# A change to a kernel

A Trainium2 kernel in Tile. Each change is traced through the code before it is run; then its result is given, and at the end why.

## The inputs

From the reference program:

~~~python
D_MODEL = 1024
BATCH = 1
SEQ = 2048
DEPTH = 1
CTX_LEN = 256
GRID_W = 64
N_MIXERS = 4
BRANCH_W = D_MODEL // 2
MIX_W = N_MIXERS * BRANCH_W
HEAD_DIM = 64
N_HEADS_A = BRANCH_W // HEAD_DIM
A_CONV = 4
RG_C = 8.0
B_CONV = 3
C_CONV = 31
POOL_WINDOWS = (2, 4, 8, 16)
POOL_GROUP = BRANCH_W // len(POOL_WINDOWS)
N_IN_SLOTS = 11
IN_W = N_IN_SLOTS * BRANCH_W
RMS_EPS = 1e-6
LN_EPS = 1e-5
kernel_name = "hybrid_parallel_group_flow_backbone"
_drawn_inputs = setup_inputs
def setup_inputs(seed: int = 0) -> dict:
    key = jax.random.key(seed)
    ks = jax.random.split(key, 26)
    f32 = jnp.float32
    nrm = lambda k, shape, s: jax.random.normal(k, shape, f32) * s
    u = jax.random.uniform(ks[12], (DEPTH, 2, BRANCH_W), f32, minval=0.9, maxval=0.999)
    pa = u ** (1.0 / RG_C)
    a_lam = jnp.log(pa) - jnp.log1p(-pa)
    return {
        "x": nrm(ks[0], (BATCH, SEQ, D_MODEL), 1.0),
        "c": nrm(ks[1], (BATCH, D_MODEL), 1.0),
        "ctx": nrm(ks[2], (BATCH, CTX_LEN, D_MODEL), 1.0),
        "c_ctx": nrm(ks[3], (D_MODEL,), 1.0),
        "mod_w": nrm(ks[4], (DEPTH, D_MODEL, 3 * D_MODEL), 0.5 * D_MODEL ** -0.5),
        "mod_b": nrm(ks[5], (DEPTH, 3 * D_MODEL), 0.02),
        "norm_g": 1.0 + nrm(ks[6], (DEPTH, D_MODEL), 0.05),
        "w_in": nrm(ks[7], (DEPTH, D_MODEL, IN_W), D_MODEL ** -0.5),
        "w_out": nrm(ks[8], (DEPTH, MIX_W, D_MODEL), MIX_W ** -0.5),
        "a_conv": nrm(ks[9], (DEPTH, 2, A_CONV, BRANCH_W), A_CONV ** -0.5),
        "a_wr": nrm(ks[10], (DEPTH, 2, N_HEADS_A, HEAD_DIM, HEAD_DIM), HEAD_DIM ** -0.5),
        "a_br": nrm(ks[11], (DEPTH, 2, BRANCH_W), 0.1),
        "a_wi": nrm(ks[13], (DEPTH, 2, N_HEADS_A, HEAD_DIM, HEAD_DIM), HEAD_DIM ** -0.5),
        "a_bi": nrm(ks[14], (DEPTH, 2, BRANCH_W), 0.1),
        "a_lam": a_lam,
        "b_conv": nrm(ks[15], (DEPTH, B_CONV, BRANCH_W), B_CONV ** -0.5),
        "c_conv": nrm(ks[16], (DEPTH, C_CONV, BRANCH_W), C_CONV ** -0.5),
        "c_ln_g": 1.0 + nrm(ks[17], (DEPTH, BRANCH_W), 0.05),
        "c_ln_b": nrm(ks[18], (DEPTH, BRANCH_W), 0.02),
        "c_pw": nrm(ks[19], (DEPTH, BRANCH_W, BRANCH_W), BRANCH_W ** -0.5),
        "c_pw_b": nrm(ks[20], (DEPTH, BRANCH_W), 0.02),
        "d_w": nrm(ks[21], (DEPTH, len(POOL_WINDOWS), POOL_GROUP, POOL_GROUP), POOL_GROUP ** -0.5),
        "d_b": nrm(ks[22], (DEPTH, len(POOL_WINDOWS), POOL_GROUP), 0.02),
        "d_scale": 1.0 + nrm(ks[23], (DEPTH, BRANCH_W), 0.1),
        "final_g": 1.0 + nrm(ks[24], (D_MODEL,), 0.05),
    }
def setup_inputs(seed=0):
    import zlib
    import numpy as np
    out = dict(_drawn_inputs(seed))
    spreads = {}
    factors = {'ctx': 200.0,
     'a_br': 8.0,
     'a_bi': 5.6,
     'c_ln_g': 22.802,
     'c_ln_b': 55.519,
     'c_pw_b': 41.663,
     'd_b': 8.0,
     'd_scale': 6.321,
     'c_ctx': 2.73}
    for name, (base, spread) in spreads.items():
        noise = np.random.default_rng([zlib.crc32(name.encode()), seed]).standard_normal(out[name].shape)
        drawn = base * np.exp(spread * noise) if base else spread * noise
        out[name] = __import__('jax').numpy.asarray(drawn.astype(out[name].dtype))
    for name, factor in factors.items():
        out[name] = (out[name] * factor).astype(out[name].dtype)
    return out
~~~

## The kernel

This version passes the check below.

~~~python
from contextlib import ExitStack
import concourse.bass as bass
import concourse.tile as tile
from concourse import mybir
from concourse.masks import make_identity
from concourse._compat import with_exitstack
F32 = mybir.dt.float32
F32R = mybir.dt.float32r
AF = mybir.ActivationFunctionType
ALU = mybir.AluOpType
MUL, ADD, SUB = ALU.mult, ALU.add, ALU.subtract
P = 128
T = 2048
D = 1024
TC = 256
W = 512
NK = D // P
NQ = W // P
NB = T // 512
GW = 64
GR = T // GW
WINS = (2, 4, 8, 16)
RG_C = 8.0
RMS_EPS = 1e-6
LN_EPS = 1e-5
R_C, R_CK, R_MODB, R_NG, R_ACONV, R_BR, R_BI, R_LAM, R_BCONV, R_CCONV = 0, 2, 4, 10, 12, 20, 22, 24, 26, 29
R_LNG, R_LNB, R_PWB, R_DB, R_DSC, R_ALL = 60, 61, 62, 63, 64, 65
R_EARLY = 12
URGENT = 1000000
JOBS = (
    "X0 Y0 c0 G6 B0 G1 G5 A0 D1 b0 G3 G0 C1 B1 A1 G7 G2 C2 c1 c2 G4 A2 C3 b1 B2 D0 D2 c3 A3 d0 D3 B3 a0 "
    "F2 d1 F0 a1 b2 F3 F1 a2 b3 d2"
)
VA, ZA, BB, BC, BV, ZB, CA, CG, ZC, DV, ZD = range(11)
@with_exitstack
def flow_backbone_kernel(
    ctx: ExitStack, tc: tile.TileContext, x, c, ctx_in, c_ctx, mod_w, mod_b, norm_g, w_in, w_out,
    a_conv, a_wr, a_br, a_wi, a_bi, a_lam, b_conv, c_conv, c_ln_g, c_ln_b, c_pw, c_pw_b,
    d_w, d_b, d_scale, final_g, inv_cnt, out,
):
    nc = tc.nc
    PSUM = bass.MemoryType.PSUM
    const = ctx.enter_context(tc.tile_pool(name="const", bufs=1))
    big = ctx.enter_context(tc.tile_pool(name="big", bufs=4))
    mid = ctx.enter_context(tc.tile_pool(name="mid", bufs=3))
    wst_p = ctx.enter_context(tc.tile_pool(name="wst", bufs=2))
    wp = ctx.enter_context(tc.tile_pool(name="wp", bufs=3))
    lru_p = ctx.enter_context(tc.tile_pool(name="lru", bufs=4))
    acc_p = ctx.enter_context(tc.tile_pool(name="acc", bufs=1))
    zp = ctx.enter_context(tc.tile_pool(name="zp", bufs=3))
    bp = ctx.enter_context(tc.tile_pool(name="bp", bufs=2))
    sm = ctx.enter_context(tc.tile_pool(name="sm", bufs=2))
    dram = ctx.enter_context(tc.tile_pool(name="dram", bufs=1, space=bass.MemoryType.DRAM))
    pm = ctx.enter_context(tc.tile_pool(name="pm", bufs=4, space=PSUM))
    pa = ctx.enter_context(tc.tile_pool(name="pa", bufs=2, space=PSUM))
    pg = ctx.enter_context(tc.tile_pool(name="pg", bufs=2, space=PSUM))
    def l4(name, dt=F32, shape=(P, 1024)):
        return lru_p.tile(list(shape), dt, tag="l4", name=name)
    def z2(name, shape=(P, 512)):
        return zp.tile(list(shape), F32, tag="z2", name=name)
    def b2(name):
        return bp.tile([P, 512], F32, tag="b2", name=name)
    def mid_t(name, shape, dt=F32):
        return mid.tile(list(shape), dt, tag="mid", name=name)
    def main_ps(name):
        return pm.tile([P, 512], F32, tag="pm", name=name)
    def aux_ps(name):
        return pa.tile([P, 512], F32, tag="pa", name=name)
    def gate_ps(name):
        return pg.tile([P, 512], F32, tag="pg", name=name)
    def follow(later, earlier, reason):
        dep = mybir.DependencyInfo(mybir.DependencyClass.NoSync, mybir.DependencyReason.DATA)
        tc.add_manual_dep(later.ins, earlier.ins.name, dep, reason=reason)
    def split(hi, lo, src, sub=None):
        nc.scalar.activation(hi, src, AF.Copy)
        (sub or nc.vector).tensor_tensor(lo, src, hi.bitcast(F32), op=SUB)
    rows1 = z2("rows1", shape=(R_EARLY, W))
    for eng, r, n, src in (
        (nc.scalar, R_C, 2, c.rearrange("b (h w) -> (b h) w", w=W)),
        (nc.scalar, R_CK, 2, c_ctx.rearrange("(h w) -> h w", w=W)),
        (nc.gpsimd, R_MODB, 6, mod_b.rearrange("l (h w) -> (l h) w", w=W)),
        (nc.gpsimd, R_NG, 2, norm_g.rearrange("l (h w) -> (l h) w", w=W)),
    ):
        with tc.high_priority(offset=3 * URGENT):
            eng.dma_start(rows1[r : r + n, :], src)
    modw_t = [big.tile([P, NK, D], F32, tag="big", name=f"modw{part}") for part in range(2)]
    def load_modw(kk):
        for part in (1, 0):
            e = part * D + 256 * kk
            nc.sync.dma_start(
                modw_t[part][:, :, 256 * kk : 256 * kk + 256],
                mod_w[0, :, e : e + 256].rearrange("(k p) e -> p k e", p=P),
            )
    xs = [[l4(f"xt{i}") for i in range(4)]]
    def load_x(b):
        for i in range(4):
            nc.sync.dma_start(xs[b][i], x[0, (4 * b + i) * P : (4 * b + i + 1) * P, :])
    with tc.high_priority(offset=2 * URGENT):
        load_modw(0)
        load_x(0)
        for kk in range(1, 4):
            load_modw(kk)
    ident = const.tile([P, P], F32, name="ident")
    with tc.high_priority(offset=3 * URGENT):
        make_identity(nc, ident)
    onesm = const.tile([P, P], F32R, name="onesm")
    nc.scalar.activation(onesm, ident, AF.Copy, bias=1.0 / W, scale=0.0)
    fixed = const.tile([P, 4], F32, name="fixed")
    ones2, eps_rms, eps_ln = fixed[:, 0:2], fixed[:, 2:3], fixed[:, 3:4]
    for t, v in ((ones2, 1.0), (eps_rms, RMS_EPS), (eps_ln, LN_EPS)):
        nc.vector.memset(t, v)
    pt = const.tile([P, NQ, R_ALL], F32, name="pt")
    def par(r, q):
        return pt[:, q, r : r + 1]
    def transpose_rows(rows, r0, n):
        ps = aux_ps("pps")
        for q in range(NQ):
            nc.tensor.transpose(ps[:, q * P : q * P + n], rows[:, q * P : (q + 1) * P], ident[:n, :n])
        nc.vector.tensor_copy(pt[:, :, r0 : r0 + n], ps.rearrange("p (q n) -> p q n", n=P)[:, :, :n])
    with tc.high_priority(offset=3 * URGENT):
        transpose_rows(rows1, 0, R_EARLY)
    sc = const.tile([P, NK, 2], F32, name="sc")
    schl = const.tile([P, NK, 4], F32R, name="schl")
    pick = const.tile([4, 2], F32, name="pick")
    nc.vector.tensor_tensor(pick, ident[:4, 0:2], ident[:4, 2:4], op=ADD)
    modw_hl = big.tile([P, 2, 2, NK, 256], F32R, tag="big", name="modwhl")
    gk = const.tile([P, NK], F32, name="gk")
    mb = const.tile([P, 24], F32, name="mb")
    with tc.high_priority(offset=3 * URGENT):
        for w in range(2):
            r = R_C + 2 * w
            nc.scalar.activation(sc[:, :, w].rearrange("p (h q) -> p q h", q=NQ), pt[:, :, r : r + 2], AF.Silu)
        split(schl[:, :, 0:2], schl[:, :, 2:4], sc)
    nc.vector.tensor_copy(gk.rearrange("p (h q) -> p q h", q=NQ), pt[:, :, R_NG : R_NG + 2])
    nc.vector.tensor_copy(mb.rearrange("p (h q) -> p q h", q=NQ), pt[:, :, R_MODB : R_MODB + 6])
    mod = const.tile([P, 3, NK, 2], F32, name="mod")
    smul = const.tile([P, NK, 2], F32, name="smul")
    def mod_products(which, w, acc):
        nc.vector.tensor_scalar(acc, w(0), sc[:, 0, which : which + 1], None, op0=MUL)
        for k in range(1, NK):
            nc.vector.scalar_tensor_tensor(acc, w(k), sc[:, k, which : which + 1], acc, op0=MUL, op1=ADD)
    def mod_sums(part, e0, n, which, acc):
        ps = aux_ps("modps")
        for e in range(n):
            nc.tensor.matmul(ps[:, 2 * e : 2 * e + 2], lhsT=acc[:, e * P : (e + 1) * P], rhs=ones2, start=True, stop=True)
        m = part * NK + e0
        nc.vector.tensor_tensor(mod[:, part, e0 : e0 + n, which], ps[:, : 2 * n : 2], mb[:, m : m + n], op=ADD)
    def mod_scale(s, which):
        return nc.vector.scalar_tensor_tensor(smul[:, s, which], mod[:, 1, s, which], 1.0, gk[:, s], op0=ADD, op1=MUL)
    mod_end = [None]
    def modulation_pair(kk):
        cols = slice(256 * kk, 256 * kk + 256)
        ps = aux_ps("modps")[:4, :]
        for part in (1, 0):
            for h in range(2):
                ks = slice(4 * h, 4 * h + 4)
                hi, lo = (modw_hl[:, part, i, ks] for i in range(2))
                split(hi, lo, modw_t[part][:, ks, cols])
                for n, t in enumerate((hi, lo)):
                    for k in range(4):
                        nc.tensor.matmul(
                            ps[:, 256 * part : 256 * part + 256], lhsT=schl[:, 4 * h + k, :], rhs=t[:, k, :],
                            start=(h == 0 and n == 0 and k == 0), stop=(h == 1 and n == 1 and k == 3),
                        )
        row = b2("modrow")[:4, :]
        nc.vector.tensor_copy(row, ps)
        pt2 = aux_ps("modpt")
        for e in range(4):
            nc.tensor.matmul(pt2[:, 2 * e : 2 * e + 2], lhsT=row[:, e * P : (e + 1) * P], rhs=pick, start=True, stop=True)
        e0 = 2 * kk
        for part in (1, 0):
            nc.vector.tensor_tensor(
                mod[:, part, e0 : e0 + 2], pt2[:, 4 * part : 4 * part + 4].rearrange("p (k w) -> p k w", w=2),
                mb[:, part * NK + e0 : part * NK + e0 + 2].unsqueeze(2).broadcast_to([P, 2, 2]), op=ADD,
            )
        for w in range(2):
            mod_end[0] = mod_scale(slice(2 * kk, 2 * kk + 2), w)
    def mod_tile(part, e, which, acc, ws):
        n = NK // len(ws)
        for i, t in enumerate(ws):
            r, col = i * n * P, part * D + e * P
            nc.sync.dma_start(t, mod_w[0, r : r + n * P, col : col + P].rearrange("(k p) e -> p k e", p=P))
        mod_products(which, lambda k: ws[k // n][:, k % n, :], acc)
    def prepare(xs, which, dst, junk, first=None):
        n = len(xs)
        ss = sm.tile([P, 2, 4], F32, tag="ss", name="ss")
        rs = sm.tile([P, 4], F32, tag="rs", name="rs")
        for i in range(n):
            for u in range(2):
                half = xs[i][:, 512 * u : 512 * (u + 1)]
                if first is None and u == 1:
                    nc.vector.scalar_tensor_tensor(junk(i, u), half, 1.0, half, op0=MUL, op1=MUL, accum_out=ss[:, u, i : i + 1])
                else:
                    nc.scalar.activation(junk(i, u), half, AF.Square, accum_out=ss[:, u, i : i + 1])
        ss = ss[:, 0, :], ss[:, 1, :]
        nc.vector.tensor_tensor(ss[0][:, :n], ss[0][:, :n], ss[1][:, :n], op=ADD)
        ss = ss[0]
        nc.scalar.activation(rs[:, :n], ss[:, :n], AF.Sqrt, bias=eps_rms, scale=1.0 / D)
        nc.vector.reciprocal(rs[:, :n], rs[:, :n])
        for i in range(n):
            scaled = nc.vector.tensor_scalar(xs[i], xs[i], rs[:, i : i + 1], None, op0=MUL)
            if first is None:
                follow(scaled, mod_end[0], "the modulation goes first")
        m = n * P
        for kk in range(NK // 2):
            if first is not None:
                with tc.high_priority(offset=URGENT):
                    first(kk)
            hi, lo = dst(kk)
            for u in range(2):
                k = 2 * kk + u
                hf = z2("hf")[:, :m]
                ps = gate_ps("xps") if u == 1 or first is not None else aux_ps("xps")
                src = ps[:, :m]
                for i in range(n):
                    nc.tensor.transpose(ps[:, i * P : (i + 1) * P], xs[i][:, k * P : (k + 1) * P], ident)
                if u == 0 and first is None:
                    nc.vector.tensor_scalar(
                        hf, src, smul[:, k, which : which + 1], mod[:, 0, k, which : which + 1], op0=MUL, op1=ADD
                    )
                else:
                    nc.scalar.activation(
                        hf, src, AF.Identity, bias=mod[:, 0, k, which : which + 1], scale=smul[:, k, which : which + 1]
                    )
                split(hi[:, u], lo[:, u], hf)
    hb = []
    def prepare_block(b, xs, first=None):
        t = big.tile([P, NK, 2, 512], F32R, tag="big", name=f"hb{b}")
        prepare(
            xs, 0, lambda kk: (t[:, 2 * kk : 2 * kk + 2, 0, :], t[:, 2 * kk : 2 * kk + 2, 1, :]),
            lambda i, u: t[:, 2 * i + u, u, :] if b > 0 else gate_ps("xsq"), first,
        )
        hb.append(t)
    def load_w(slot, q, spare=False, sub=None):
        col = slot * W + q * P
        res = []
        with tc.high_priority(offset=URGENT):
            for hf in range(2):
                ws = wst_p.tile([P, 4, P], F32, tag="wst", name="ws")
                r = hf * 512
                nc.sync.dma_start(ws, w_in[0, r : r + 512, col : col + P].rearrange("(k p) e -> p k e", p=P))
                if spare and hf == 1:
                    both = acc_p.tile([P, 2, 4, P], F32R, tag="acc", name="whl")
                    wh, wl = both[:, 0], both[:, 1]
                else:
                    wh = wp.tile([P, 4, P], F32R, tag="wh", name="wh")
                    wl = wp.tile([P, 4, P], F32R, tag="wl", name="wl")
                split(wh, wl, ws, sub)
                res.append((wh, wl))
        return res
    def passes(w, k):
        wh, wl = w[k // 4]
        return ((wh[:, k % 4, :], 0), (wh[:, k % 4, :], 1), (wl[:, k % 4, :], 0))
    def project(slot, q, evac):
        w = load_w(slot, q)
        for pr in range(2):
            ps = [main_ps(f"ps{slot}_{q}_{2 * pr + u}") for u in range(2)]
            for k in range(NK):
                for n, (wk, part) in enumerate(passes(w, k)):
                    for u in range(2):
                        nc.tensor.matmul(
                            ps[u], lhsT=wk, rhs=hb[2 * pr + u][:, k, part, :],
                            start=(k == 0 and n == 0), stop=(k == NK - 1 and n == 2),
                        )
            with tc.high_priority(offset=URGENT):
                for u in range(2):
                    evac(2 * pr + u, ps[u])
    def project_two(jobs, before=lambda b: None):
        ws = [load_w(slot, q, j == 1, nc.gpsimd if len(hb) == 1 else None) for j, (slot, q, _) in enumerate(jobs)]
        for b in range(NB):
            before(b)
            for j, (slot, q, evac) in enumerate(jobs):
                ps = main_ps(f"ps{slot}_{q}_{b}")
                for k in range(NK):
                    for n, (wk, part) in enumerate(passes(ws[j], k)):
                        nc.tensor.matmul(
                            ps, lhsT=wk, rhs=hb[b][:, k, part, :],
                            start=(k == 0 and n == 0), stop=(k == NK - 1 and n == 2),
                        )
                with tc.high_priority(offset=URGENT):
                    evac(b, ps)
    st = const.tile([P, NQ, 2], F32, name="st")
    def gate_weights(q):
        gw = bp.tile([P, 4, P], F32, tag="b2", name="gw")
        nc.gpsimd.memset(gw, 0.0)
        for g, src in enumerate((a_wr, a_wi)):
            for hh in range(2):
                s = slice(hh * 64, hh * 64 + 64)
                nc.sync.dma_start(
                    gw[s, :, s].rearrange("p (n g) o -> p n g o", g=2)[:, :, g, :],
                    src[0, :, 2 * q + hh].rearrange("n i o -> i n o"),
                )
        return gw
    def split_gate_weights(q):
        gh = sm.tile([P, 4, P], F32R, tag="gwh", name="gwh", bufs=1)
        gl = sm.tile([P, 4, P], F32R, tag="gwl", name="gwl", bufs=1)
        split(gh, gl, gate_weights(q))
        return gh, gl
    last_act = [None]
    def lru_block(v, base, n, q, d, gw, init, tile4):
        w0 = R_ACONV + 4 * d
        o = base if d == 0 else base + 3
        xc = tile4("xc")
        nc.vector.tensor_scalar(xc, v[:, o : o + n], par(w0, q), None, op0=MUL)
        for k in range(1, 4):
            nc.vector.scalar_tensor_tensor(xc, v[:, o + k : o + k + n], par(w0 + k, q), xc, op0=MUL, op1=ADD)
        if n == TC:
            terms = ((gw, xc),)
        else:
            xh, xl = tile4("xh", F32R), tile4("xl", F32R)
            split(xh, xl, xc)
            terms = ((gw[0], xh), (gw[0], xl), (gw[1], xh))
        sig = []
        for g, bias in ((1, R_BI + d), (0, R_BR + d)):
            pss = []
            for u in range(0, n, 512):
                m = min(512, n - u)
                ps = gate_ps("gps")[:, :m]
                for i, (w, xx) in enumerate(terms):
                    nc.tensor.matmul(
                        ps, lhsT=w[:, 2 * d + g, :], rhs=xx[:, u : u + m], start=(i == 0), stop=(i == len(terms) - 1)
                    )
                pss.append((u, m, ps))
            dst = tile4("gate")
            for u, m, ps in pss:
                nc.scalar.activation(dst[:, u : u + m], ps, AF.Sigmoid, bias=par(bias, q))
            sig.append(dst)
        ig, r = sig
        a = tile4("a")
        nc.scalar.activation(a, r, AF.Exp, scale=nsp8[:, q, d : d + 1])
        nc.scalar.activation(r, r, AF.Tanh, scale=sp8[:, q, d : d + 1])
        nc.vector.tensor_tensor(ig, ig, xc, op=MUL)
        nc.scalar.activation(xc, a, AF.Square)
        nc.vector.scalar_tensor_tensor(xc, xc, 1.0, r, op0=ADD, op1=MUL)
        last_act[0] = nc.scalar.activation(xc, xc, AF.Sqrt)
        nc.vector.tensor_tensor(ig, ig, xc, op=MUL)
        if d == 0:
            nc.vector.tensor_tensor_scan(xc, a, ig, init, op0=MUL, op1=ADD)
        else:
            nc.vector.tensor_tensor_scan(xc[:, ::-1], a[:, ::-1], ig[:, ::-1], init, op0=MUL, op1=ADD)
        return xc
    def dram_t(name):
        return [dram.tile([P, 1024], F32, name=f"{name}_{pr}", tag=f"{name}_{pr}") for pr in range(2)]
    y_d = {(g, q): dram_t(f"y{g}{q}") for g in "abcd" for q in range(NQ)}
    dv_d = [dram_t(f"dv{q}") for q in range(NQ)]
    u_d = [dram_t(f"u{q}") for q in range(NQ)]
    cat_d = [dram.tile([P, 4, 16, P], F32, name=f"cat{b}", tag=f"cat{b}") for b in range(NB)]
    def to_cat(b, ch, y):
        nc.gpsimd.dma_start(cat_d[b][:, :, ch, :], y.rearrange("p (i t) -> p i t", t=P))
    def gated(g, q):
        ch = 4 * "abcd".index(g) + q
        def one(b, ps):
            sz = z2("sz")
            nc.scalar.activation(sz, ps, AF.Silu)
            if g == "c":
                nc.gpsimd.dma_start(y_d[g, q][b // 2][:, 512 * (b % 2) : 512 * (b % 2 + 1)], sz)
                return
            yt = z2("yt")
            nc.sync.dma_start(yt, y_d[g, q][b // 2][:, 512 * (b % 2) : 512 * (b % 2 + 1)])
            nc.vector.tensor_tensor(sz, sz, yt, op=MUL)
            to_cat(b, ch, sz)
        return one
    def c_slots(q):
        v = mid_t("vc", (P, T + 30))
        nc.gpsimd.memset(v[:, 0:15], 0.0)
        nc.gpsimd.memset(v[:, T + 15 : T + 30], 0.0)
        def ev_g(b, ps):
            nc.scalar.activation(v[:, 15 + 512 * b : 15 + 512 * (b + 1)], ps, AF.Sigmoid)
        def ev_a(b, ps):
            s = v[:, 15 + 512 * b : 15 + 512 * (b + 1)]
            nc.vector.tensor_tensor(s, ps, s, op=MUL)
        return v, ev_g, ev_a
    def c_conv31(v, q):
        for pr in range(2):
            o = 1024 * pr
            acc = acc_p.tile([P, 1024], F32, tag="acc", name="cacc")
            nc.vector.tensor_scalar(acc, v[:, o : o + 1024], par(R_CCONV, q), None, op0=MUL)
            for k in range(1, 31):
                nc.vector.scalar_tensor_tensor(acc, v[:, o + k : o + k + 1024], par(R_CCONV + k, q), acc, op0=MUL, op1=ADD)
            nc.gpsimd.dma_start(u_d[q][pr], acc)
    def group_c(q):
        v, ev_g, ev_a = c_slots(q)
        project(CG, q, ev_g)
        project(CA, q, ev_a)
        c_conv31(v, q)
    with tc.high_priority(offset=URGENT):
        prepare_block(0, xs[0], modulation_pair)
    def mid_pair():
        xm = [mid_t(f"xm{i}", (P, 2, D)) for i in range(2)]
        return [xm[i // 2][:, i % 2, :] for i in range(4)]
    xs.append(mid_pair())
    load_x(1)
    xs.append([l4(f"xt{i}") for i in range(4)])
    load_x(2)
    xs.append(mid_pair())
    load_x(3)
    def next_block(b):
        if b > 0:
            with tc.high_priority(offset=URGENT):
                prepare_block(b, xs[b])
    v0, ev_g, ev_a = c_slots(0)
    project_two([(CG, 0, ev_g), (CA, 0, ev_a)], next_block)
    rows2 = z2("rows2", shape=(R_ALL - R_EARLY, W))
    for r, n, src in (
        (R_ACONV, 8, a_conv.rearrange("l n k w -> (l n k) w")), (R_BR, 2, a_br.rearrange("l n w -> (l n) w")),
        (R_BI, 2, a_bi.rearrange("l n w -> (l n) w")), (R_LAM, 2, a_lam.rearrange("l n w -> (l n) w")),
        (R_BCONV, 3, b_conv.rearrange("l k w -> (l k) w")), (R_CCONV, 31, c_conv.rearrange("l k w -> (l k) w")),
        (R_LNG, 1, c_ln_g), (R_LNB, 1, c_ln_b), (R_PWB, 1, c_pw_b), (R_DB, 1, d_b.rearrange("l g w -> l (g w)")),
        (R_DSC, 1, d_scale),
    ):
        nc.sync.dma_start(rows2[r - R_EARLY : r - R_EARLY + n, :], src)
    transpose_rows(rows2, R_EARLY, R_ALL - R_EARLY)
    lam = pt[:, :, R_LAM : R_LAM + 2]
    sp8 = const.tile([P, NQ, 2], F32, name="sp8")
    nsp8 = const.tile([P, NQ, 2], F32, name="nsp8")
    softplus = const.tile([P, 3, NQ, 2], F32, name="softplus")
    l1, l2, l3 = (softplus[:, i] for i in range(3))
    nc.scalar.activation(l1, lam, AF.Abs)
    nc.scalar.activation(l1, l1, AF.Exp, scale=-1.0)
    nc.vector.tensor_scalar(l2, l1, 2.0, None, op0=ADD)
    nc.vector.reciprocal(l2, l2)
    nc.vector.tensor_tensor(l1, l1, l2, op=MUL)
    nc.vector.tensor_tensor(l2, l1, l1, op=MUL)
    nc.vector.memset(l3, 1.0 / 19.0)
    for n in (17, 15, 13, 11, 9, 7, 5, 3, 1):
        nc.vector.tensor_tensor(l3, l3, l2, op=MUL)
        nc.vector.tensor_scalar(l3, l3, 1.0 / n, None, op0=ADD)
    nc.vector.tensor_tensor(l3, l3, l1, op=MUL)
    nc.vector.tensor_scalar(l2, lam, -1.0, 0.0, op0=MUL, op1=ALU.max)
    nc.vector.scalar_tensor_tensor(l3, l3, 2.0, l2, op0=MUL, op1=ADD)
    nc.vector.tensor_scalar(sp8, l3, RG_C, None, op0=MUL)
    nc.vector.tensor_scalar(nsp8, l3, -RG_C, None, op0=MUL)
    def context():
        def ctx_tiles():
            t = l4("lctx", shape=(P, 4, TC))
            it = iter(range(4))
            return lambda name: t[:, next(it), :]
        ct = [l4(f"ct{i}") for i in range(2)]
        for i in range(2):
            nc.sync.dma_start(ct[i], ctx_in[0, i * P : (i + 1) * P, :])
        hc = [mid_t(f"hc{i}", (P, 4, 2, TC), F32R) for i in range(2)]
        def dst(kk):
            t = hc[kk // 2][:, 2 * (kk % 2) : 2 * (kk % 2) + 2]
            return t[:, :, 0, :], t[:, :, 1, :]
        with tc.high_priority(offset=URGENT):
            prepare(ct, 1, dst, lambda i, u: gate_ps("xsq"))
        vx = []
        for q in range(NQ):
            w = load_w(VA, q)
            if q % 2 == 0:
                vx.append(l4("vctx", shape=(P, 2, 6 + TC)))
                nc.gpsimd.memset(vx[-1], 0.0)
            ps = aux_ps("psc")[:, :TC]
            for k in range(NK):
                for n, (wk, part) in enumerate(passes(w, k)):
                    nc.tensor.matmul(
                        ps, lhsT=wk, rhs=hc[k // 4][:, k % 4, part, :],
                        start=(k == 0 and n == 0), stop=(k == NK - 1 and n == 2),
                    )
            with tc.high_priority(offset=URGENT):
                nc.scalar.activation(vx[-1][:, q % 2, 3 : 3 + TC], ps, AF.Copy)
        for q in range(NQ):
            gw = gate_weights(q)
            for d in range(2):
                y = lru_block(vx[q // 2][:, q % 2, :], 0, TC, q, d, gw, 0.0, ctx_tiles())
                nc.vector.tensor_copy(st[:, q, d : d + 1], y[:, TC - 1 : TC] if d == 0 else y[:, 0:1])
    def group_a(q):
        v = mid_t("va", (P, T + 6))
        nc.gpsimd.memset(v[:, 0:3], 0.0)
        nc.gpsimd.memset(v[:, T + 3 : T + 6], 0.0)
        def evac(b, ps):
            nc.scalar.activation(v[:, 3 + 512 * b : 3 + 512 * (b + 1)], ps, AF.Copy)
        project(VA, q, evac)
        gw = split_gate_weights(q)
        last = const.tile([P, 1], F32, name=f"lastf{q}")
        lastb = const.tile([P, 1], F32, name=f"lastb{q}")
        for pr in range(2):
            y = lru_block(v, 1024 * pr, 1024, q, 0, gw, st[:, q, 0:1] if pr == 0 else last, l4)
            if pr == 0:
                nc.vector.tensor_copy(last, y[:, 1023:1024])
            nc.gpsimd.dma_start(y_d["a", q][pr], y)
        for pr in (1, 0):
            y = lru_block(v, 1024 * pr, 1024, q, 1, gw, st[:, q, 1:2] if pr == 1 else lastb, l4)
            if pr == 1:
                nc.vector.tensor_copy(lastb, y[:, 0:1])
            for u in range(2):
                s = slice(512 * u, 512 * (u + 1))
                yf = b2("yf2")
                nc.sync.dma_start(yf, y_d["a", q][pr][:, s])
                nc.vector.tensor_tensor(yf, y[:, s], yf, op=ADD)
                nc.gpsimd.dma_start(y_d["a", q][pr][:, s], yf)
    def group_b(q):
        v = mid_t("vb", (P, T + 2))
        nc.gpsimd.memset(v[:, 0:1], 0.0)
        nc.gpsimd.memset(v[:, T + 1 : T + 2], 0.0)
        def ev_c(b, ps):
            nc.scalar.activation(v[:, 1 + 512 * b : 1 + 512 * (b + 1)], ps, AF.Copy)
        def ev_v(b, ps):
            s = v[:, 1 + 512 * b : 1 + 512 * (b + 1)]
            nc.vector.tensor_tensor(s, ps, s, op=MUL)
        def ev_b(b, ps):
            o = 512 * b
            cv = z2("cvb")
            nc.vector.tensor_scalar(cv, v[:, o : o + 512], par(R_BCONV, q), None, op0=MUL)
            for k in (1, 2):
                nc.vector.scalar_tensor_tensor(cv, v[:, o + k : o + k + 512], par(R_BCONV + k, q), cv, op0=MUL, op1=ADD)
            nc.vector.tensor_tensor(cv, ps, cv, op=MUL)
            nc.gpsimd.dma_start(y_d["b", q][b // 2][:, 512 * (b % 2) : 512 * (b % 2 + 1)], cv)
        project(BC, q, ev_c)
        project(BV, q, ev_v)
        project(BB, q, ev_b)
    def group_d(q):
        h = WINS[q] // 2
        g = mid_t("gd", (P, GR, GW))
        gf = g.rearrange("p r c -> p (r c)")
        def evac(b, ps):
            s = slice(512 * b, 512 * (b + 1))
            nc.scalar.activation(gf[:, s], ps, AF.Copy)
            if b % 2 == 1:
                s = slice(512 * (b - 1), 512 * (b + 1))
                nc.gpsimd.dma_start(dv_d[q][b // 2], gf[:, s])
        project(DV, q, evac)
        dw = sm.tile([P, P], F32, tag="dw", name="dw")
        nc.gpsimd.dma_start(dw, d_w[0, q])
        for rows, n in ((False, GW), (True, GR)):
            def along(t):
                return t.rearrange("p r c -> p c r") if rows else t
            t = along(g)
            if h > 1:
                pre = acc_p.tile([P, h - 1, GW] if rows else [P, GR, h - 1], F32, tag="acc", name="pre")
                pv = along(pre)
                nc.vector.tensor_copy(pv, t[:, :, 0 : h - 1])
                k = 1
                while k < h - 1:
                    rv = pv[:, :, ::-1]
                    nc.vector.tensor_tensor(rv[:, :, 0 : h - 1 - k], rv[:, :, 0 : h - 1 - k], rv[:, :, k : h - 1], op=ADD)
                    k *= 2
            k = 1
            while k < h:
                nc.vector.tensor_tensor(t[:, :, 0 : n - k], t[:, :, 0 : n - k], t[:, :, k:n], op=ADD)
                k *= 2
            rv = t[:, :, ::-1]
            nc.vector.tensor_tensor(rv[:, :, 0 : n - h], rv[:, :, 0 : n - h], rv[:, :, h:n], op=ADD)
            if h > 1:
                nc.vector.tensor_tensor(t[:, :, 1:h], t[:, :, 1:h], pv, op=ADD)
        dbs = sm.tile([P, 1], F32, tag="dbs", name="dbs")
        nc.vector.tensor_tensor(dbs, par(R_DB, q), par(R_DSC, q), op=MUL)
        for b in range(NB):
            o, s = 512 * (b % 2), gf[:, 512 * b : 512 * (b + 1)]
            ic = b2("ic")
            nc.sync.dma_start(ic, inv_cnt[q : q + 1, 512 * b : 512 * (b + 1)].broadcast_to([P, 512]))
            nc.vector.tensor_tensor(s, s, ic, op=MUL)
            dv = b2("dvr")
            nc.sync.dma_start(dv, dv_d[q][b // 2][:, o : o + 512])
            nc.vector.tensor_tensor(s, s, dv, op=SUB)
            ps = gate_ps("dps")
            nc.tensor.matmul(ps, lhsT=dw, rhs=s, start=True, stop=True)
            nc.scalar.activation(s, ps, AF.Identity, bias=dbs, scale=par(R_DSC, q))
            nc.gpsimd.dma_start(y_d["d", q][b // 2][:, o : o + 512], s)
    pw = []
    def finish_c(b):
        if not pw:
            for i in range(NQ):
                ws = wst_p.tile([P, W], F32, tag="wst", name="pws")
                load = nc.scalar.dma_start(ws, c_pw[0, i * P : (i + 1) * P, :])
                follow(load, last_act[0], "the tiles of the recurrence are free after its last block")
                t = l4("pw", F32R, (P, 2, W))
                nc.scalar.activation(t[:, 0, :], ws, AF.Copy)
                nc.vector.tensor_tensor(t[:, 1, :], ws, t[:, 0, :].bitcast(F32), op=SUB)
                pw.append(t)
        if True:
            o = 512 * (b % 2)
            u = mid_t("uc", (P, NQ, 512))
            uf = u.rearrange("p q t -> p (q t)")
            for q in range(NQ):
                nc.sync.dma_start(u[:, q, :], u_d[q][b // 2][:, o : o + 512])
            def column_mean(name, src, t):
                nc.vector.tensor_tensor(t[:, :1024], src[:, :1024], src[:, 1024:], op=ADD)
                nc.vector.tensor_tensor(t[:, :512], t[:, :512], t[:, 512:1024], op=ADD)
                hl = acc_p.tile([P, 2, 512], F32R, tag="acc", name="hl")
                split(hl[:, 0, :], hl[:, 1, :], t[:, :512])
                ps = aux_ps(name)
                for i in range(2):
                    nc.tensor.matmul(ps, lhsT=onesm, rhs=hl[:, i, :], start=(i == 0), stop=(i == 1))
                return ps
            s = mid_t("us", (P, T))
            mu = column_mean("mups", uf, s)
            for q in range(NQ):
                nc.vector.tensor_tensor(u[:, q, :], u[:, q, :], mu, op=SUB)
            nc.scalar.activation(s, uf, AF.Square)
            var = column_mean("varps", s, s)
            rs = s[:, :512]
            nc.scalar.activation(rs, var, AF.Sqrt, bias=eps_ln)
            nc.vector.reciprocal(rs, rs)
            for q in range(NQ):
                nc.vector.tensor_tensor(u[:, q, :], u[:, q, :], rs, op=MUL)
                nc.scalar.activation(u[:, q, :], u[:, q, :], AF.Silu, bias=par(R_LNB, q), scale=par(R_LNG, q))
            hi = mid_t("uh", (P, NQ, 512), F32R)
            lo = mid_t("ul", (P, NQ, 512), F32R)
            for q in range(NQ):
                split(hi[:, q, :], lo[:, q, :], u[:, q, :])
            for e in range(NQ):
                ps = aux_ps("pwps")
                es = slice(e * P, (e + 1) * P)
                for q in range(NQ):
                    for n, (w, a) in enumerate(((0, hi), (0, lo), (1, hi))):
                        nc.tensor.matmul(
                            ps, lhsT=pw[q][:, w, es], rhs=a[:, q, :], start=(q == 0 and n == 0), stop=(q == NQ - 1 and n == 2)
                        )
                y, zt = u[:, e, :], b2("zt")
                nc.sync.dma_start(zt, y_d["c", e][b // 2][:, o : o + 512])
                nc.scalar.activation(y, ps, AF.Identity, bias=par(R_PWB, e))
                nc.vector.tensor_tensor(y, y, zt, op=MUL)
                to_cat(b, 8 + e, y)
    def gate_mod(e):
        acc = sm.tile([P, P], F32, tag="macc", name="macc", bufs=1)
        mod_tile(2, e, 0, acc, [b2("mws").rearrange("p (k e) -> p k e", e=P) for _ in range(2)])
        mod_sums(2, e, 1, 0, acc)
    Z = {"a": ZA, "b": ZB, "c": ZC, "d": ZD}
    def z(g, q):
        project(Z[g], q, gated(g, q))
    run = {
        "A": group_a, "B": group_b, "C": group_c, "D": group_d, "F": finish_c, "G": gate_mod,
        "X": lambda _: context(), "Y": lambda _: c_conv31(v0, 0),
    }
    todo = JOBS.split()
    for job in todo:
        q = int(job[1])
        if job[0] in "abcd":
            z(job[0], q)
        else:
            run[job[0]](q)
    gps = aux_ps("gateT")
    gcol = sm.tile([P, NK], F32, tag="gcol", name="gcol", bufs=1)
    nc.vector.tensor_copy(gcol, mod[:, 2, :, 0])
    nc.tensor.transpose(gps[:NK, :P], gcol, ident)
    grow = sm.tile([NK, P], F32, tag="grow", name="grow", bufs=1)
    nc.vector.tensor_copy(grow, gps[:NK, :P])
    gd = dram.tile([NK, P], F32, name="gd", tag="gd")
    nc.sync.dma_start(gd, grow)
    project_two([(ZD, 3, gated("d", 3)), (ZA, 3, gated("a", 3))])
    GO = (1, 2, 3, 0)
    wo = {}
    for g in GO:
        t = big.tile([P, NQ, 2, D], F32R, tag="big", name=f"wo{g}")
        for q in range(NQ):
            for hf in range(2):
                s = slice(512 * hf, 512 * (hf + 1))
                with tc.high_priority(offset=URGENT):
                    ws = b2("wos") if hf and g in (3, 0) else wst_p.tile([P, 512], F32, tag="wst", name="wos")
                    nc.sync.dma_start(ws, w_out[0, (4 * g + q) * P : (4 * g + q + 1) * P, s])
                    split(t[:, q, 0, s], t[:, q, 1, s], ws)
        wo[g] = t
    gf = mid_t("gf", (P, 2, D))
    gate, fg = gf[:, 0, :], gf[:, 1, :]
    nc.sync.dma_start(gate, gd.rearrange("k p -> (k p)").unsqueeze(0).broadcast_to([P, D]))
    nc.sync.dma_start(fg, final_g.unsqueeze(0).broadcast_to([P, D]))
    for i in range(16):
        ps = [main_ps(f"yps{i}_{u}") for u in range(2)]
        xt = l4("xo")
        nc.sync.dma_start(xt, x[0, i * P : (i + 1) * P, :])
        last = i == 15
        parts = []
        if i == 0:
            first = [mid_t(f"c{h}0", (P, 4, 4, P), F32R) for h in "hl"]
        for j, g in enumerate(GO):
            if i > 0:
                ct = z2("cto", shape=(P, 4, P))
            else:
                if j % 2 == 0:
                    ct2 = l4("cto2", shape=(P, 2, 4, P))
                ct = ct2[:, j % 2]
            nc.sync.dma_start(ct, cat_d[i // 4][:, i % 4, 4 * g : 4 * g + 4, :])
            if i == 0:
                ch, cl = first[0][:, j], first[1][:, j]
            elif last and j == 3:
                both = acc_p.tile([P, 2, 4, P], F32R, tag="acc", name="chl")
                ch, cl = both[:, 0], both[:, 1]
            else:
                ch = wp.tile([P, 4, P], F32R, tag="wh", name="ch")
                cl = wp.tile([P, 4, P], F32R, tag="wl", name="cl")
            with tc.high_priority(offset=2 * URGENT if i == 0 else URGENT):
                split(ch, cl, ct)
            parts += [
                (a[:, q, :], wo[g][:, q, part, :]) for q in range(NQ) for a, part in ((ch, 0), (ch, 1), (cl, 0))
            ]
        yt = l4("yo")
        ss = sm.tile([P, 2], F32, tag="oss", name="oss")
        rs = sm.tile([P, 1], F32, tag="ors", name="ors")
        hs = [slice(512 * u, 512 * (u + 1)) for u in range(2)]
        for us in ((0,), (1,)) if last else ((0, 1),):
            for n, (a, w) in enumerate(parts):
                for u in us:
                    nc.tensor.matmul(ps[u], lhsT=a, rhs=w[:, hs[u]], start=(n == 0), stop=(n == len(parts) - 1))
            s = slice(512 * us[0], 512 * (us[-1] + 1))
            for u in us:
                nc.vector.tensor_tensor(yt[:, hs[u]], ps[u], gate[:, hs[u]], op=MUL)
            nc.vector.tensor_tensor(xt[:, s], xt[:, s], yt[:, s], op=ADD)
            nc.scalar.activation(yt[:, s], xt[:, s], AF.Square, accum_out=ss[:, us[0] : us[0] + 1])
        if last:
            nc.vector.tensor_tensor(ss[:, 0:1], ss[:, 0:1], ss[:, 1:2], op=ADD)
        nc.scalar.activation(rs, ss[:, 0:1], AF.Sqrt, bias=eps_rms, scale=1.0 / D)
        nc.vector.reciprocal(rs, rs)
        for s in hs if last else (slice(0, D),):
            nc.vector.scalar_tensor_tensor(xt[:, s], xt[:, s], rs, fg[:, s], op0=MUL, op1=MUL)
            nc.sync.dma_start(out[0, i * P : (i + 1) * P, s], xt[:, s])
_INS = ["x", "c", "ctx", "c_ctx", "mod_w", "mod_b", "norm_g", "w_in", "w_out", "a_conv", "a_wr", "a_br", "a_wi",
        "a_bi", "a_lam", "b_conv", "c_conv", "c_ln_g", "c_ln_b", "c_pw", "c_pw_b", "d_w", "d_b", "d_scale", "final_g"]
_OUTS = [((1, T, D), "float32")]
def _inverse_counts():
    import numpy as np
    r, cidx = np.arange(GR), np.arange(GW)
    res = np.zeros((len(WINS), T), np.float32)
    for i, w in enumerate(WINS):
        nr = np.clip(r + w // 2, 0, GR) - np.clip(r - w // 2, 0, GR)
        ncl = np.clip(cidx + w // 2, 0, GW) - np.clip(cidx - w // 2, 0, GW)
        res[i] = (1.0 / (nr[:, None] * ncl[None, :])).reshape(-1)
    return res
def kernel(**inputs):
    import numpy as _np
    import concourse.bacc as _bacc
    import concourse.tile as _tile
    from concourse import mybir as _mybir
    from concourse.bass_utils import run_bass_kernel_spmd as _run
    nc = _bacc.Bacc("TRN2", target_bir_lowering=False, num_devices=1)
    arrays, args = {}, []
    named = [(n, _np.ascontiguousarray(inputs[n])) for n in _INS] + [("inv_cnt", _inverse_counts())]
    for name, a in named:
        arrays[f"in_{name}_dram"] = a
        args.append(nc.dram_tensor(f"in_{name}_dram", a.shape, _mybir.dt.from_np(a.dtype), kind="ExternalInput").ap())
    for i, (shape, dtype) in enumerate(_OUTS):
        dt = _mybir.dt.from_np(_np.dtype(dtype))
        args.append(nc.dram_tensor(f"out_{i}_dram", shape, dt, kind="ExternalOutput").ap())
    with _tile.TileContext(nc, schedule_with_timeline_sim=True) as tc:
        flow_backbone_kernel(tc, *args)
    r = _run(nc, [arrays], core_ids=[0])
    got = tuple(r.results[0][f"out_{i}_dram"] for i in range(len(_OUTS)))
    return got[0]
~~~

## The check

Each version is built for the chip and then run in the instruction-level simulator with its race detector on. The run must end, and the outputs must be finite and agree with the reference within bounds. A version can fail by a data race, a semaphore race, a deadlock, NaN or inf, wrong values, a read of memory that it has not written, or a refusal by the build. The simulator fills memory that was never written with NaN and refuses most reads of bytes that still belong to an earlier tile. Tile gives a tile its slot at its first write; tiles of one tag take their slots in the order in which the code first writes them, while other ready work may be reordered; a deadlock over slots is found when the kernel is built.

## Change 1, to the kernel above

~~~diff
--- before.py
+++ after.py
@@ -281,21 +281,20 @@
                     evac(b, ps)
     st = const.tile([P, NQ, 2], F32, name="st")
     def gate_weights(q):
-        gw = bp.tile([P, 4, P], F32, tag="b2", name="gw")
-        nc.gpsimd.memset(gw, 0.0)
-        for g, src in enumerate((a_wr, a_wi)):
+        gw = bp.tile([P, 2, P], F32, tag="b2", name="gw")
+        for g, src in enumerate((a_wi, a_wr)):
             for hh in range(2):
-                s = slice(hh * 64, hh * 64 + 64)
+                o = 64 * (g ^ hh)
                 nc.sync.dma_start(
-                    gw[s, :, s].rearrange("p (n g) o -> p n g o", g=2)[:, :, g, :],
-                    src[0, :, 2 * q + hh].rearrange("n i o -> i n o"),
+                    gw[hh * 64 : hh * 64 + 64, :, o : o + 64], src[0, :, 2 * q + hh].rearrange("n i o -> i n o")
                 )
         return gw
     def split_gate_weights(q):
-        gh = sm.tile([P, 4, P], F32R, tag="gwh", name="gwh", bufs=1)
-        gl = sm.tile([P, 4, P], F32R, tag="gwl", name="gwl", bufs=1)
+        gh = sm.tile([P, 2, P], F32R, tag="gwh", name="gwh", bufs=1)
+        gl = sm.tile([P, 2, P], F32R, tag="gwl", name="gwl", bufs=1)
         split(gh, gl, gate_weights(q))
         return gh, gl
+    HALVES = (slice(0, 64), slice(64, 128))
     last_act = [None]
     def lru_block(v, base, n, q, d, gw, init, tile4):
         w0 = R_ACONV + 4 * d
@@ -305,35 +304,39 @@
         for k in range(1, 4):
             nc.vector.scalar_tensor_tensor(xc, v[:, o + k : o + k + n], par(w0 + k, q), xc, op0=MUL, op1=ADD)
         if n == TC:
-            terms = ((gw, xc),)
+            terms = [((gw, xc),)]
         else:
-            xh, xl = tile4("xh", F32R), tile4("xl", F32R)
-            split(xh, xl, xc)
-            terms = ((gw[0], xh), (gw[0], xl), (gw[1], xh))
-        sig = []
-        for g, bias in ((1, R_BI + d), (0, R_BR + d)):
-            pss = []
-            for u in range(0, n, 512):
-                m = min(512, n - u)
-                ps = gate_ps("gps")[:, :m]
-                for i, (w, xx) in enumerate(terms):
+            terms = []
+            for u in range(2):
+                hl = l4(f"xhl{u}", F32R, (P, 2, 512))
+                split(hl[:, 0], hl[:, 1], xc[:, 512 * u : 512 * (u + 1)])
+                terms.append(((gw[0], hl[:, 0]), (gw[0], hl[:, 1]), (gw[1], hl[:, 0])))
+        ig, rx = tile4("gate"), tile4("gate")
+        for u in range(0, n, 512):
+            m = min(512, n - u)
+            us = slice(u, u + m)
+            pss = [gate_ps("gps")[:, :m] for _ in range(2)]
+            for i, (w, xx) in enumerate(terms[u // 512]):
+                for hh, hs in enumerate(HALVES):
                     nc.tensor.matmul(
-                        ps, lhsT=w[:, 2 * d + g, :], rhs=xx[:, u : u + m], start=(i == 0), stop=(i == len(terms) - 1)
+                        pss[hh], lhsT=w[hs, d, :], rhs=xx[hs, :m], start=(i == 0), stop=(i == len(terms[0]) - 1)
                     )
-                pss.append((u, m, ps))
-            dst = tile4("gate")
-            for u, m, ps in pss:
-                nc.scalar.activation(dst[:, u : u + m], ps, AF.Sigmoid, bias=par(bias, q))
-            sig.append(dst)
-        ig, r = sig
+            for hh, hs in enumerate(HALVES):
+                other = HALVES[1 - hh]
+                nc.scalar.activation(ig[hs, us], pss[hh][hs], AF.Sigmoid, bias=par(R_BI + d, q)[hs])
+                nc.scalar.activation(rx[other, us], pss[hh][other], AF.Sigmoid, bias=brx[other, q, d : d + 1])
         a = tile4("a")
-        nc.scalar.activation(a, r, AF.Exp, scale=nsp8[:, q, d : d + 1])
-        nc.scalar.activation(r, r, AF.Tanh, scale=sp8[:, q, d : d + 1])
+        def of_rx(dst, func, k):
+            for hh, hs in enumerate(HALVES):
+                other = HALVES[1 - hh]
+                nc.scalar.activation(dst[hs], rx[other], func, scale=spx[other, k, q, d : d + 1])
+        of_rx(a, AF.Exp, 1)
         nc.vector.tensor_tensor(ig, ig, xc, op=MUL)
-        nc.scalar.activation(xc, a, AF.Square)
-        nc.vector.scalar_tensor_tensor(xc, xc, 1.0, r, op0=ADD, op1=MUL)
-        last_act[0] = nc.scalar.activation(xc, xc, AF.Sqrt)
-        nc.vector.tensor_tensor(ig, ig, xc, op=MUL)
+        of_rx(xc, AF.Tanh, 0)
+        nc.scalar.activation(rx, a, AF.Square)
+        nc.vector.scalar_tensor_tensor(rx, rx, 1.0, xc, op0=ADD, op1=MUL)
+        last_act[0] = nc.scalar.activation(rx, rx, AF.Sqrt)
+        nc.vector.tensor_tensor(ig, ig, rx, op=MUL)
         if d == 0:
             nc.vector.tensor_tensor_scan(xc, a, ig, init, op0=MUL, op1=ADD)
         else:
@@ -411,8 +414,8 @@
         nc.sync.dma_start(rows2[r - R_EARLY : r - R_EARLY + n, :], src)
     transpose_rows(rows2, R_EARLY, R_ALL - R_EARLY)
     lam = pt[:, :, R_LAM : R_LAM + 2]
-    sp8 = const.tile([P, NQ, 2], F32, name="sp8")
-    nsp8 = const.tile([P, NQ, 2], F32, name="nsp8")
+    spx = const.tile([P, 2, NQ, 2], F32, name="spx")
+    brx = const.tile([P, NQ, 2], F32, name="brx")
     softplus = const.tile([P, 3, NQ, 2], F32, name="softplus")
     l1, l2, l3 = (softplus[:, i] for i in range(3))
     nc.scalar.activation(l1, lam, AF.Abs)
@@ -428,8 +431,11 @@
     nc.vector.tensor_tensor(l3, l3, l1, op=MUL)
     nc.vector.tensor_scalar(l2, lam, -1.0, 0.0, op0=MUL, op1=ALU.max)
     nc.vector.scalar_tensor_tensor(l3, l3, 2.0, l2, op0=MUL, op1=ADD)
-    nc.vector.tensor_scalar(sp8, l3, RG_C, None, op0=MUL)
-    nc.vector.tensor_scalar(nsp8, l3, -RG_C, None, op0=MUL)
+    for hh, hs in enumerate(HALVES):
+        other = HALVES[1 - hh]
+        nc.scalar.activation(spx[other, 0], l3[hs], AF.Copy, scale=RG_C)
+        nc.scalar.activation(spx[other, 1], l3[hs], AF.Copy, scale=-RG_C)
+        nc.scalar.activation(brx[other], pt[hs, :, R_BR : R_BR + 2], AF.Copy)
     def context():
         def ctx_tiles():
             t = l4("lctx", shape=(P, 4, TC))
~~~

### Trace

1. Hunks in order.
 - `gate_weights`: `gw` (tag `b2`) shrinks from [P,4,P] to [P,2,P], the `memset` goes, and four DMAs write new places.
 - `split_gate_weights`: tags `gwh`/`gwl` shrink to [P,2,P]; `HALVES` is new.
 - `lru_block` operands: `xh`/`xl` become two `xhl{u}` tiles of tag `l4`. The gate matmuls contract over 64 partitions into two `pg` tiles.
 - `lru_block` results: `rx` holds the r gate with its partition halves swapped, and `of_rx` swaps them back. Temporaries `xc` and `rx` change roles.
 - Constants: `spx` and `brx` replace `sp8` and `nsp8`, written with swapped halves.

2. Without the memset, is every byte of `gw` written? `o = 64 * (g ^ hh)`.
 - g=0 (a_wi): hh=0 writes partitions 0-63, columns 0-63; hh=1 writes 64-127, columns 64-127.
 - g=1 (a_wr): hh=0 writes 0-63, columns 64-127; hh=1 writes 64-127, columns 0-63.
 The middle `:` covers both directions, so four disjoint blocks fill the tile. The source `src[0, :, 2*q+hh]` is [2,64,64], rearranged to i n o = [64,2,64], and the destination is [64,2,64]. `split` then reads all of it.

3. What does each product hold? With hh=0, `lhsT=w[0:64, d, :]` is [wi0 | wr0], and `rhs=xx[0:64, :m]` is head 0. Output partitions 0-63 are the i gate of channels 0-63; 64-127 are the r gate of channels 0-63. With hh=1 the weights are [wr1 | wi1]: partitions 64-127 are i of channels 64-127, and 0-63 are r of channels 64-127. The middle index is now d alone, which matches n in the load. The removed zero blocks added nothing to the sums.

4. Evacuation. `ig[hs, us]` reads `pss[hh][hs]`: i lands on its own channels with bias `par(R_BI + d, q)[hs]`. `rx[other, us]` reads `pss[hh][other]`: for hh=0, partitions 64-127 hold r of channels 0-63. Its bias `brx[other]` was written from `pt[hs, :, R_BR : R_BR + 2]`, so `brx[64:128]` holds channels 0-63, as required. Both halves of `ig` and `rx` are written for every column: u=0 and 512 when n=1024, and columns 0-255 when n=256.

5. Swap back. `of_rx` writes `dst[hs]` from `rx[other]` with `spx[other, k, q, d:d+1]`. `spx[other]` comes from `l3[hs]`, so for hh=0 scale, input and result all concern channels 0-63. Shapes: `l3[hs]` is [64,4,2] and `spx[other, 0]` is [64,4,2]; `brx[other]` is the same shape. All three sources are written before these Copies, and `context()` runs later.

6. Is an activation from partitions 64-127 to 0-63 legal? Every start is 0 or 64 and each operand names its partitions through dim 0, the form the Trainium skill's SBUF page asks for. It does not directly state that ScalarE may shift between start partitions; its held-instruction model for VectorE does allow input and output start quadrants to differ. The pointer scale and bias share the input's start. How the builder forms the default zero bias for an input at partition 64 is not printed. Some risk remains here, though no printed line contradicts it.

7. VectorE: could an instruction now take two SBUF inputs in different quadrants? `ig*xc`, the `rx` product and `ig*rx` use whole tiles starting at partition 0, and so do the splits. No such pair arises.

8. Matmul legality and banks. K=64 at partitions 0 and 64 gives row tiles at 0 and 64, with lhsT and rhs sharing `hs`; M=128 and N is at most 512. The Trainium skill's PSUM page says two different row tiles must not write one bank at the same time. Here `pss` is two `gate_ps` tiles, each a full bank, and each accumulates only from its own row tile. Do interleaved starts clear each other? Term 0 gives `start` on bank A then bank B, terms 1 and 2 follow, and each zero region is its own bank. At u=512 the two tiles need new slots; `pg` has 2, freed only after the activations of u=0 have read them, so a row-tile change in a bank passes through that wait.

9. Slots of `l4` (4) in `group_a`. First-write order: `xc`, `xhl0`, `xhl1`, `ig`, `rx`, `a`. The first four fill the slots once the previous block's y is released by its DMA, copy or adds, none of which needs this block's gates. Is `rx` stuck? Its first write follows the six matmuls of u=0, the last readers of `xhl0`, so that slot frees. No u=1 instruction is needed. Then u=1 matmuls read `xhl1`, its slot frees and `a` takes it. Live at the end: `xc`, `ig`, `rx`, `a`, exactly four. The `pg` tiles of u=1 wait on the u=0 activations, which wait only on `ig` and `rx` slots. No cycle.

10. Context: `ctx_tiles()` yields four views; calls are `xc`, gate, gate, `a` = four, with no `StopIteration`. `terms` has one entry, `terms[0 // 512]` is valid, and start and stop are both true. `rhs` is `xc[hs, :256]` in F32 against F32 `gw`.

11. Order of reuse. `ig*xc` reads xc before Tanh overwrites it; Square overwrites `rx` after both `of_rx` calls read it. Tile tracks those overlaps. Value: (a²+1)·tanh(8·sp·r) = 1−a², then sqrt, times ig: the same as before. The scan writes `xc` from `a` and `ig`.

12. Queues and space. The first writer of `gw` moves from gpsimd to the sync DMAs, which previously waited behind that memset's slot anyway. `b2` users are released by matmuls, the split, VectorE work or store DMAs already issued. Constants grow by 32 bytes while `gwh` and `gwl` free 2 KiB; xhl tiles are 2·512·4 = 4096 bytes, the `l4` size. `last_act` is still the Sqrt on ScalarE. No printed line still reads `sp8` or `nsp8`, and rebinding `hs` and `other` in the outer function reaches no closure.

13. Weighing: layout, biases, scales, slots and banks all close. The riskiest new access is the shifted read `rx[other]` into `dst[hs]`, closed for values by `spx[other, 0], l3[hs]` and the matching `brx` line; its legality in the builder is the residual doubt. The forecast is a pass.

Verdict before the run: it passes the check (chance of passing: 88 in 100).

### Result

The version passed the check. It also gave the right result on a Trainium2 chip.

## Why change 1 passed

A near version deadlocked:

~~~text
DeadlockException: Deadlock detected!
Tile dw_5848 (needed by I-5849, InstDMACopy from kernel.py::528) is waiting for a slot of tag 'dw' (without tag= or offset=, a tile's tag is its name) of pool 'sm' (bufs=2); all of that tag's slots are held by dw_2597, dw_5683.
Tile dbs_5866 (needed by I-5867, InstTensorTensor from kernel.py::551) is waiting for a slot of tag 'dbs' (without tag= or offset=, a tile's tag is its name) of pool 'sm' (bufs=2); all of that tag's slots are held by dbs_2609, dbs_5687.
Tile gps_2297 (needed by I-2299, InstMatmult from kernel.py::319) is waiting for a slot of tag 'pg' of pool 'pg' (bufs=2); all of that tag's slots are held by gps_2285, gps_2286.
[cut]
~~~

From that version to this one:

~~~diff
--- before.py
+++ after.py
@@ -305,9 +305,11 @@
             nc.vector.scalar_tensor_tensor(xc, v[:, o + k : o + k + n], par(w0 + k, q), xc, op0=MUL, op1=ADD)
         if n == TC:
-            terms = ((gw, xc),)
+            terms = [((gw, xc),)]
         else:
-            xh, xl = tile4("xh", F32R), tile4("xl", F32R)
-            split(xh, xl, xc)
-            terms = ((gw[0], xh), (gw[0], xl), (gw[1], xh))
+            terms = []
+            for u in range(2):
+                hl = l4(f"xhl{u}", F32R, (P, 2, 512))
+                split(hl[:, 0], hl[:, 1], xc[:, 512 * u : 512 * (u + 1)])
+                terms.append(((gw[0], hl[:, 0]), (gw[0], hl[:, 1]), (gw[1], hl[:, 0])))
         ig, rx = tile4("gate"), tile4("gate")
         for u in range(0, n, 512):
@@ -315,8 +317,8 @@
             us = slice(u, u + m)
             pss = [gate_ps("gps")[:, :m] for _ in range(2)]
-            for i, (w, xx) in enumerate(terms):
+            for i, (w, xx) in enumerate(terms[u // 512]):
                 for hh, hs in enumerate(HALVES):
                     nc.tensor.matmul(
-                        pss[hh], lhsT=w[hs, d, :], rhs=xx[hs, us], start=(i == 0), stop=(i == len(terms) - 1)
+                        pss[hh], lhsT=w[hs, d, :], rhs=xx[hs, :m], start=(i == 0), stop=(i == len(terms[0]) - 1)
                     )
             for hh, hs in enumerate(HALVES):
~~~

The tightest place is tag `l4`, pool `lru`, with `bufs=4`, in `lru_block` at n = 1024. Both halves of `rx` come out of the same PSUM tiles as `ig`, so `rx` needs a slot before the u=512 matmuls run.

In the near version `xh` and `xl` each span 1024 columns. `xc`, `xh`, `xl` and `ig` fill the four slots. `rx` needs one of them, but `xh` and `xl` are read until the u=512 matmuls. Those need `pg` tiles, and both slots are held by the u=0 pair until the activations into `rx` have read them. The message shows this last link: `gps_2297` waits while `gps_2285` and `gps_2286` hold `pg`. The `rx` link is cut off or not shown, so it is read from the code. The `dw` and `dbs` waits are likely downstream.

Here `hl = l4(f"xhl{u}", F32R, (P, 2, 512))` splits by column block. After six u=0 matmuls `xhl0` is dead and `rx` takes its slot; `xhl1` later gives way to `a`.

The kernel before the change also used whole `xh` and `xl`. It was protected because it ran one gate at a time: the second gate's matmuls finished reading both before its result tile was first written.

The rule comes from the code's `bufs` and the message: a slot must be freeable without work that waits on the new tile.

The trace in hindsight. Step 9 decided it: it ordered the first writes, counted six u=0 matmuls, and showed that `rx` needs no u=512 instruction. Recounted, it holds: four slots, then `xhl0` to `rx` and `xhl1` to `a`. The 32 bytes of constants and 2 KiB freed in step 12 also hold, as do the four blocks of step 2. Step 13 ranked the shifted partition read as the riskiest access, while the near version broke on the slots that step 9 had closed.

Step 6 rested on unprinted builder behaviour for the default bias. The simulator pass settles that the build accepts it; the correct chip run settles that the shifted activations and two row tiles work there.

To carry over. When a change makes one loop trip fill two pooled result tiles, list the first writes per tag and check that the second result's slot frees without a later trip whose PSUM tiles wait on that result. Operand tiles that span all trips are the ones to suspect.
